# A change to a kernel

A Trainium2 kernel in Tile for eight cores. Each change is traced through the code before it is run; then its result is given, and at the end why.

## The inputs

From the reference program:

~~~python
D_MODEL = 1024
BATCH = 1
SEQ = 1024
DEPTH = 2
GRID_W = 64
CTX_LEN = 256
N_MIXERS = 4
N_A = (DEPTH + 3) // N_MIXERS
N_B = (DEPTH + 2) // N_MIXERS
N_C = (DEPTH + 1) // N_MIXERS
N_D = DEPTH // N_MIXERS
EPS = 1e-6
ROPE_THETA = 10000.0
Q_BLOCK = 128
D_RNN = 1280
RG_BLOCKS = 8
RG_BW = D_RNN // RG_BLOCKS
RG_CONV = 4
RG_CONV_LEFT = 2
RG_C = 8.0
NA_HEADS = 16
NA_DH = D_MODEL // NA_HEADS
NA_KR = 8
NA_KC = 16
GQA_HEADS = 16
GQA_KV = 4
GQA_GROUP = GQA_HEADS // GQA_KV
GQA_DH = D_MODEL // GQA_HEADS
DIFF_HEADS = 8
DIFF_DH = D_MODEL // (2 * DIFF_HEADS)
D_FF = 2816
FFN_CONV = 3
kernel_name = 'hybrid_interleaved_diffusion_trunk'
~~~

## The kernel

This version passes the check below. Parts that the changes do not touch are left out, as marked.

~~~python
import numpy as np
import concourse.bass as bass
from concourse import mybir
from concourse.libnrt import PhysicalAddress, get_dma_mask_from_physical, logical_to_physical_core_id
A = mybir.ActivationFunctionType
O = mybir.AluOpType
BF = mybir.dt.bfloat16
F32 = mybir.dt.float32
GROUPS = [list(range(8))]
ALL8 = ("core_a", "core_b", "hbm")
EPS = 1e-6
NEG = -1e30
def input_shard_spec():
    return {
        "x": (None, ALL8, None),
        "ctx": (None, ALL8, None),
        "rg_conv_w": (None, None, ALL8),
        "rg_conv_b": (None, ALL8),
        "rg_wa": (None, None, ALL8, None, None),
        "rg_wx": (None, None, ALL8, None, None),
        "rg_ba": (None, None, ALL8),
        "rg_bx": (None, None, ALL8),
# ... lines 23 to 25 left out
def kernel(tc, ins, outs):
# ... lines 27 to 44 left out
    ET = mybir.EngineType
    def behind(dmas, trig):
        for d in dmas:
            tc.add_manual_dep(d.ins, trig.ins.name, Sync, reason="load behind the send")
    def exchange(items):
        with tc.collective(replica_groups=GROUPS, shared_outs=[d for d, _, _, _ in items], sems=1) as cc:
            (recv,) = cc.sems
            inc = 0
            for d, s, key, pat in items:
                inc += cc.remote_dma_broadcast_einops(d, s, remote_sem=recv, **{key: pat})
            cc.wait_inc(recv, inc, acquire=[d for d, _, _, _ in items])
            return cc.last_trigger
    PIECES = ((0, 1), (1, 3), (3, 5), (5, 7), (7, 8))
    PIECE_OF = [0, 1, 1, 2, 2, 3, 3, 4]
    with ExitStack() as es0:
        es0.enter_context(tc.manual_schedule(engines={ET.PE, ET.Activation, ET.DVE}))
        def opener(es, name):
            pl = es.enter_context(tc.sbuf_pool(name=name, bufs=1, reuse_waits="tile"))
            return lambda shape, dt, name: pl.tile(shape, dt, name=name)
        def psum(name, bufs=2):
            return tc.psum_pool(name=name, bufs=bufs, reuse_waits="tile")
        t = opener(es0, "persist")
        wd = t([128, 22, 1024], BF, "wd")
        wup = t([128, 8, 704], BF, "wup")
        prm = t([128, 60], F32, "prm")
        rgA = t([128, 11], F32, "rgA")
        rgC = t([64, 11], F32, "rgC")
        ffp = t([128, 3, 16], F32, "ffp")
        rpbT = t([31, 30], BF, "rpbT")
        bias = t([128, 15, 64], BF, "bias")
        gb = t([128, 1024], BF, "gb")
        resid = t([128, 8, 160], F32, "resid")
        sc = t([128, 8, 2], BF, "sc")
        MT = (2, 4, 6)
        modmine = [t([128, n, 2], F32, "modm%d" % l) for l, n in enumerate(MT)]
        modevery = [t([128, 8, 2 * n], F32, "mode%d" % l) for l, n in enumerate(MT)]
        gsl = [t([128, 8, 2], F32, "gs%d" % i) for i in range(4)]
        zp = [t([128, 8 * (b - a) * 160], BF, "zp%d" % p) for p, (a, b) in enumerate(PIECES)]
        rrt = t([128, 2], F32, "rrt")
        rrall = t([128, 1280], F32, "rrall")
        rbs = t([128, 160], F32, "rbs")
        shb = t([128, 8, 2], BF, "shb")
        wsm = t([128, 3, 2], F32, "wsm")
        nbs = t([128, 3, 2, 2], F32, "nbs")
        beff = t([128, 3, 2, 2], F32, "beff")
        mhalf = t([128, 2], F32, "mhalf")
        mst = t([128, 2], F32, "mst")
        dgr = t([128, 160], F32, "dgr")
        identf = t([128, 128], F32, "identf")
        ident = t([128, 128], BF, "ident")
        onesf = t([128, 128], F32, "onesf")
        ones = t([128, 128], BF, "ones")
        qt = t([128, 1], F32, "qt")
        dsrc = t([128, 512], BF, "dsrc")
        nc.sync.dma_start(out=identf[:], in_=ident_d[:, :])
        esL0 = ExitStack()
        esE = ExitStack()
        tL = opener(esL0, "L0")
        hA = tL([128, 8, 160], BF, "hA")
        hC = tL([32, 8, 160], BF, "hC")
        hallA = tL([128, 8, 160], BF, "hallA")
        hallB = tL([128, 2, 160], BF, "hallB")
        woA = tL([128, 8, 1024], BF, "woA")
        woB = tL([128, 2, 1024], BF, "woB")
        win = tL([128, 8, 2, 160], BF, "win")
        wgA = tL([128, 2, 2, 160], BF, "wgA")
        wgB = tL([128, 2, 2, 160], BF, "wgB")
        winC = tL([128, 8, 128], BF, "winC")
        modw1 = tL([128, 8, 768], BF, "modw1")
        modwB = wd[:, 16:20].rearrange("p a (b n) -> p (a b) n", b=2)
        dgA = tL([128, 4, 128], BF, "dgA")
        dgC = tL([128, 4, 128], BF, "dgC")
        pvs = [tL([128 if i < 2 else 64, 4], F32, "pv%d" % i) for i in range(3)]
        maskt = tL([128, 64], F32, "maskt")
        jmat = tL([31, 128], BF, "jmat")
        jmf = tL([31, 128], F32, "jmf")
        ffrows = tL([16, 352], BF, "ffrows")
        rprow = tL([30, 31], BF, "rprow")
        tE = opener(esE, "early")
        xin = tE([128, 1024], BF, "xin")
        cin = tE([32, 1024], BF, "cin")
        crow = tE([16, 128], BF, "crow")
        rows = tE([44, 128], BF, "rows")
        rgrows = tE([11, 160], BF, "rgrows")
        modwA = tE([128, 8, 256], BF, "modwA")
        sqx = tE([128, 1024], BF, "sqx")
        sqc = tE([32, 1024], BF, "sqc")
        ssx = tE([128, 2], F32, "ssx")
        dgx = tE([128, 160], BF, "dgx")
        warm = tE([128, 1], F32, "warm")
        nc.scalar.dma_start(out=crow[0:8], in_=ins["c"][0].rearrange("(k p) -> k p", p=128))
        nc.scalar.dma_start(out=crow[8:16], in_=ins["c_ctx"][:].rearrange("(k p) -> k p", p=128))
        nc.scalar.dma_start(out=rows[0:16], in_=ins["norm1_g"][:, :].rearrange("l (k p) -> (l k) p", p=128))
        nc.scalar.dma_start(out=rows[16:32], in_=ins["norm2_g"][:, :].rearrange("l (k p) -> (l k) p", p=128))
        mw0 = ins["mod_w"][0].rearrange("(k p) n -> p k n", p=128)
        nc.scalar.dma_start(out=xin[:], in_=ins["x"][0])
        nc.scalar.dma_start(out=cin[:], in_=ins["ctx"][0])
        nc.sync.dma_start(out=modwA[:], in_=mw0[:, :, bass.ds(pid * 256, 256)])
        for a_, n_, o_, l_ in ((32, 2, 0, 0), (34, 4, 2048, 0), (38, 6, 0, 1)):
            nc.sync.dma_start(out=rows[a_:a_ + n_], in_=ins["mod_b"][l_, bass.ds(pid * (128 * n_) + o_, 128 * n_)].rearrange("(k p) -> k p", p=128))
        nc.gpsimd.dma_start(out=rgrows[0:4], in_=ins["rg_conv_w"][0])
        nc.gpsimd.dma_start(out=rgrows[4:5], in_=ins["rg_conv_b"][:, :])
        nc.gpsimd.dma_start(out=rgrows[5:7], in_=ins["rg_ba"][0])
        nc.gpsimd.dma_start(out=rgrows[7:9], in_=ins["rg_bx"][0])
        nc.gpsimd.dma_start(out=rgrows[9:11], in_=ins["rg_lam"][0])
        w3 = ins["rg_w_in"][0].rearrange("(k p) n -> p k n", p=128)
        nc.sync.dma_start(out=win[:, :, 0, :], in_=w3[:, :, bass.ds(pid * 160 + 1280, 160)])
        nc.sync.dma_start(out=win[:, :, 1, :], in_=w3[:, :, bass.ds(pid * 160, 160)])
        nc.vector.memset(wgB[:], 0.0)
        for g, nm in enumerate(("rg_wa", "rg_wx")):
            nc.sync.dma_start(out=wgA[:, g], in_=ins[nm][0, :, 0, 0:128].rearrange("d p n -> p d n"))
            nc.sync.dma_start(out=wgB[0:32, g], in_=ins[nm][0, :, 0, 128:160].rearrange("d p n -> p d n"))
        nc.vector.memset(warm[:], 0.0)
        nc.scalar.activation(warm[:], warm[:], A.Silu)
        nc.vector.memset(onesf[:], 1.0)
        nc.vector.memset(ones[:], 1.0)
        nc.vector.memset(mst[:], 1.0)
        nc.vector.memset(mhalf[:], -0.5)
        nc.vector.memset(qt[:], 0.25 + 2.0 ** -24)
        nc.gpsimd.memset(dsrc[:], 0.0)
        nc.vector.tensor_copy(ident[:], identf[:])
        def md(l, mi):
            i, first = (2, 0) if l else ((0, 0) if mi < 2 else (1, 2))
            e = modevery[i][:].rearrange("p r (j c) -> p (r j) c", c=2)
            return e[:, (mi - first) * 8:(mi - first) * 8 + 8]
        def gains(l, which):
            base, mi = ((0, 1), (16, 4))[which]
            for cnd in range(2):
                nc.vector.scalar_tensor_tensor(gsl[2 * l + which][:, :, cnd], md(l, mi)[:, :, cnd], 1.0, prm[:, base + 8 * l:base + 8 * l + 8], O.add, O.mult)
        def mod_mm(ps, modw, i):
            for j in range(MT[i]):
                for k in range(8):
                    nc.tensor.matmul(ps[:, 2 * j:2 * j + 2], modw[:, k, j * 128:(j + 1) * 128], sc[:, k, :], start=(j == 0 and k == 0), stop=(k == 7), skip_group_check=True)
        def mod_send(i, ps):
            mine, every, n = modmine[i], modevery[i], MT[i]
            o = (32, 34, 38)[i]
            for cnd in range(2):
                nc.vector.tensor_tensor(mine[:, :, cnd], ps[:, 0:2 * n].rearrange("p (j c) -> p j c", c=2)[:, :, cnd], prm[:, o:o + n], O.add)
            return exchange([(every[:], mine[:].rearrange("p j c -> p (j c)"), "repeat", "R p f -> S p R f")])
        def zpv(p, nt):
            n = PIECES[p][1] - PIECES[p][0]
            return zp[p][:, 0:8 * n * nt].rearrange("p (r k t) -> p r k t", r=8, k=n)
        def parts(nt):
            return ((0, 0, 128), (1, 128, 160))[:1 if nt == 128 else 2]
        def square(pool, m, nt):
            sq = pool.tile([128, 160], BF, name="sq", bufs=4)
            nc.scalar.activation(sq[:, 0:nt], resid[:, m, 0:nt], A.Square)
            return sq
        def sq_mm(ss, sq, m, nt):
            nc.tensor.matmul(ss[:, 0:1], sq[:, 0:128], ones[:, 0:1], start=(m == 0), stop=(m == 7), skip_group_check=True)
            if nt == 160:
                nc.tensor.matmul(ss[0:32, 1:2], sq[:, 128:160], ones[:, 0:1], start=False, stop=(m == 7), skip_group_check=True)
        def dummies(ps, n, rhs=None):
            for _ in range(n):
                nc.tensor.matmul(ps[:, 0:512], ident[:], dsrc[:] if rhs is None else rhs, start=True, stop=True)
        def rstd(ss, nt):
            for n, c in ((128, 0), (32, 1))[:1 if nt == 128 else 2]:
                nc.vector.tensor_scalar(mst[0:n, c:c + 1], ss[0:n, c:c + 1], 1.0 / 1024, EPS, O.mult, O.add)
            w = 1 if nt == 128 else 2
            nc.gpsimd.tensor_tensor(rrt[:, 0:w], mst[:, 0:w], mhalf[:, 0:w], O.pow)
        def rstd_rows(ss, rb, nt):
            nc.vector.tensor_scalar(dgr[:, 0:128], identf[:], rrt[:, 0:1], None, O.mult)
            if nt == 160:
                nc.vector.tensor_scalar(dgr[0:32, 128:160], identf[0:32, 0:32], rrt[0:32, 1:2], None, O.mult)
            nc.tensor.matmul(rb[:, 0:128], onesf[:], dgr[:, 0:128], start=True, stop=True)
            if nt == 160:
                nc.tensor.matmul(rb[:, 128:160], onesf[0:32, :], dgr[0:32, 128:160], start=True, stop=True)
        def z_norm(pool, rb, p, nt):
            a, b = PIECES[p]
            zt = pool.tile([128, 2, nt], F32, name="zt", bufs=3)
            nc.vector.tensor_tensor(zt[:, 0:b - a], resid[:, a:b, 0:nt], rb[:, 0:nt].unsqueeze(1).broadcast_to([128, b - a, nt]), O.mult)
            return zt
        def z_mod(pool, zt, gs, shift, p, nt):
            a, b = PIECES[p]
            z = pool.tile([128, 2, nt], BF, name="zm", bufs=5)
            for k in range(a, b):
                for cnd, lo, hi in parts(nt):
                    i = k - a
                    if k % 2 == 0:
                        nc.scalar.activation(z[:, i, lo:hi], zt[:, i, lo:hi], A.Identity, bias=shift[:, k, cnd:cnd + 1], scale=gs[:, k, cnd:cnd + 1])
                    else:
                        nc.vector.tensor_scalar(z[:, i, lo:hi], zt[:, i, lo:hi], gs[:, k, cnd:cnd + 1], shift[:, k, cnd:cnd + 1], O.mult, O.add)
            return z[:, 0:b - a]
        def z_send(zs, nt):
            outs_ = [zpv(p, nt) for p in range(5)]
            with tc.collective(replica_groups=GROUPS, shared_outs=outs_, sems=5) as cc:
                incs = [cc.remote_dma_broadcast_einops(outs_[p], zs[p], remote_sem=cc.sems[p], repeat="R p k f -> S p R k f") for p in range(5)]
                for p in range(5):
                    cc.wait_inc(cc.sems[p], incs[p], acquire=[outs_[p]])
                return cc.last_trigger
        def boundary(pool, pp, ss, gs, shift, nt):
            dm = pp.tile([128, 512], F32, name="sm")
            dummies(dm, 4)
            rb = ss[:, 8:168]
            rstd(ss, nt)
            rstd_rows(ss, rb, nt)
            dummies(dm, 11)
            zs = []
            for p in range(5):
                zt = z_norm(pool, rb, p, nt)
                zs.append(z_mod(pool, zt, gs, shift, p, nt))
            return z_send(zs, nt)
        def zchunk(c, k, nt=160):
            p = PIECE_OF[k]
            z = zpv(p, nt)
            if c < 2:
                return z[:, 4 * c:4 * c + 4, k - PIECES[p][0], 0:128]
            return z[:, :, k - PIECES[p][0], 128:160]
        def pchunk(ps, c, rows_=slice(0, 128)):
            if c < 2:
                return ps[rows_, c, :].rearrange("p (r t) -> p r t", t=128)
            return ps[rows_, 2, 0:256].rearrange("p (r t) -> p r t", t=32)
        def flat(ps, rows_=slice(0, 128)):
            return ps[rows_].rearrange("p a b -> p (a b)")
        def proj(pp, specs, nt=160, mid=None):
            pss = [pp.tile([128, 3, 512], F32, name="big") for _ in specs]
# ... lines 261 to 271 left out
        def out_proj(pp, pool, phases, gate, nt, gs=None, between=None):
            ps0 = pp.tile([128, 3, 512], F32, name="big")
            ps1 = pp.tile([128, 3, 512], F32, name="big")
            ss = pp.tile([128, 512], F32, name="sm")
            def o(m):
                ps = (ps0, ps1)[m % 2]
                if m < 6:
                    return ps[:, m // 2, 0:nt]
                return ps[:, 0, 160:160 + nt]
# ... lines 281 to 290 left out
            for m in range(8):
                for i, (lhs, rhs) in enumerate(terms):
                    nc.tensor.matmul(o(m), lhs(m), rhs, start=(i == 0 and nph == 1), stop=(i == len(terms) - 1), skip_group_check=True)
                for cnd, a, b in parts(nt):
                    nc.vector.scalar_tensor_tensor(resid[:, m, a:b], o(m)[:, a:b], gate[:, m, cnd:cnd + 1], resid[:, m, a:b], O.mult, O.add)
                if gs is not None:
                    p = PIECE_OF[m]
                    if m == PIECES[p][0]:
                        zs.append(pool.tile([128, 2, nt], BF, name="zm", bufs=5))
# ... lines 300 to 310 left out
        def rra(nt):
            return rrall[:, 0:8 * nt].rearrange("p (r t) -> p r t", r=8)
        def rstd_send(ss, nt):
            rstd(ss, nt)
            def rest():
                rb = ss[:, 8:168]
                rstd_rows(ss, rb, nt)
                nc.vector.tensor_copy(rbs[:, 0:nt], rb[:, 0:nt])
                return exchange([(rra(nt), rbs[:, 0:nt], "repeat", "R p f -> S p R f")])
            return rest
        def up_shift(l, ps):
            nc.scalar.activation(shb[:], md(l, 3), A.Copy)
            for j, m in enumerate((128, 128, 96)):
                for gv in range(2):
                    o = (j * 2 + gv) * 2
                    for k in range(8):
                        nc.tensor.matmul(ps[0:m, o:o + 2], wup[:, k, gv * 352 + j * 128:gv * 352 + j * 128 + m], shb[:, k, :], start=(k == 0), stop=(k == 7), skip_group_check=True)
            for m, js in ((128, slice(0, 2)), (96, slice(2, 3))):
                nc.scalar.activation(nbs[0:m, js], ps[0:m, 0:12].rearrange("p (j g c) -> p j g c", j=3, g=2)[:, js], A.Copy, scale=-1.0)
        def up_bias(l):
            for m, js in ((128, slice(0, 2)), (96, slice(2, 3))):
                f = ffp[0:m].rearrange("p j (g l i) -> p j g l i", g=2, l=2)[:, js, :, l]
                wsum, nb = wsm[0:m, js], nbs[0:m, js]
                nc.vector.tensor_tensor(wsum, f[:, :, :, 0], f[:, :, :, 1], O.add)
                nc.vector.tensor_tensor(wsum, wsum, f[:, :, :, 2], O.add)
                for cnd in range(2):
                    be = beff[0:m, js, :, cnd]
                    nc.vector.tensor_tensor(be, nb[:, :, :, cnd], wsum, O.mult)
                    nc.vector.tensor_tensor(be, f[:, :, :, 3], be, O.subtract)
        esN = ExitStack()
        npl = esN.enter_context(tc.sbuf_pool(name="nrm", bufs=1, reuse_waits="tile"))
        with psum("ps0", 1) as pp:
            tpb = pp.tile([128, 1024], BF, name="tpb")
            psmod = pp.tile([128, 512], F32, name="psmod")
            zps = [pp.tile([128, 512], F32, name="zps%d" % i) for i in range(3)]
            xt = pp.tile([128, 8, 256], BF, name="xt")
            psd = pp.tile([128, 512], F32, name="psd")
            nc.tensor.transpose(tpb[:, 64:80], crow[:], ident[0:16, 0:16])
            nc.scalar.activation(sc[:, :, 0], tpb[:, 64:72], A.Silu)
            nc.scalar.activation(sc[:, :, 1], tpb[:, 72:80], A.Silu)
            nc.scalar.activation(sqx[:], xin[:], A.Square, accum_out=ssx[:, 0:1])
            nc.vector.scalar_tensor_tensor(sqc[:], cin[:], 1.0, cin[:], O.mult, O.mult, accum_out=ssx[0:32, 1:2])
            rstd(ssx, 160)
            nc.vector.tensor_scalar(dgx[:, 0:128], ident[:], rrt[:, 0:1], None, O.mult)
            nc.vector.tensor_scalar(dgx[0:32, 128:160], ident[0:32, 0:32], rrt[0:32, 1:2], None, O.mult)
            for k in range(8):
                nc.tensor.transpose(xt[:, k, 0:128], xin[:, k * 128:(k + 1) * 128], ident[:])
                nc.tensor.transpose(xt[:, k, 128:160], cin[:, k * 128:(k + 1) * 128], ident[0:32, 0:32])
            nc.tensor.transpose(tpb[:, 0:44], rows[:], ident[0:44, 0:44])
            nc.vector.tensor_copy(prm[:, 0:44], tpb[:, 0:44])
            mod_mm(psmod, modwA, 0)
            mod_send(0, psmod)
            def zn(k):
                return zps[k // 3][:, (k % 3) * 160:(k % 3) * 160 + 160]
            for k in range(8):
                nc.tensor.matmul(zn(k)[:, 0:128], xin[:, k * 128:(k + 1) * 128], dgx[:, 0:128], start=True, stop=True, skip_group_check=True)
                nc.tensor.matmul(zn(k)[:, 128:160], cin[:, k * 128:(k + 1) * 128], dgx[0:32, 128:160], start=True, stop=True, skip_group_check=True)
            nc.tensor.transpose(tpb[:, 96:107], rgrows[:, 0:128], ident[0:11, 0:11])
            nc.tensor.transpose(tpb[0:32, 112:123], rgrows[:, 128:160], ident[0:11, 0:11])
# ... lines 370 to 373 left out
            gains(0, 0)
            zs = []
            for a_, b_ in PIECES:
                z = npl.tile([128, 2, 160], BF, name="zm", bufs=5)
                for k in range(a_, b_):
                    for cnd, lo, hi in parts(160):
                        g, sh = gsl[0][:, k, cnd:cnd + 1], md(0, 0)[:, k, cnd:cnd + 1]
                        if k in (2, 4, 6):
                            nc.scalar.activation(z[:, k - a_, lo:hi], zn(k)[:, lo:hi], A.Identity, bias=sh, scale=g)
                        else:
                            nc.vector.tensor_scalar(z[:, k - a_, lo:hi], zn(k)[:, lo:hi], g, sh, O.mult, O.add)
                zs.append(z[:, 0:b_ - a_])
            trig = z_send(zs, 160)
            nc.vector.tensor_copy(rgA[:], tpb[:, 96:107])
            nc.vector.tensor_copy(rgC[:], tpb[0:64, 112:123])
        loads = []
        for gv in range(2):
            for l in range(2):
                b = gv * 8 + l * 4
                loads.append(nc.sync.dma_start(out=ffrows[b:b + 3], in_=ins["ffn_conv_w"][l, :, bass.ds(pid * 352 + gv * 2816, 352)]))
                loads.append(nc.sync.dma_start(out=ffrows[b + 3:b + 4], in_=ins["ffn_conv_b"][l:l + 1, bass.ds(pid * 352 + gv * 2816, 352)]))
        loads.append(nc.sync.dma_start(out=rprow[:], in_=ins["na_rpb"][0].rearrange("h r c -> (h r) c")))
        loads.append(nc.sync.dma_start(out=gb[:], in_=ins["final_g"][:].unsqueeze(0).broadcast_to([128, 1024])))
        loads.append(nc.sync.dma_start(out=modwB, in_=mw0[:, :, bass.ds(pid * 512 + 2048, 512)]))
        loads.append(nc.sync.dma_start(out=maskt[:], in_=mask_d[:, :]))
        loads.append(nc.sync.dma_start(out=jmf[:], in_=jm_d[:, :]))
        loads.append(nc.sync.dma_start(out=modw1[:], in_=ins["mod_w"][1].rearrange("(k p) n -> p k n", p=128)[:, :, bass.ds(pid * 768, 768)]))
        wo3 = ins["rg_w_out"][0].rearrange("(r c) n -> c r n", r=8)
        for h in range(2):
            loads.append(nc.sync.dma_start(out=woA[:, h * 4:h * 4 + 4], in_=wo3[0:128, h * 4:h * 4 + 4]))
        for j in range(2):
            for r in range(8):
                loads.append(nc.sync.dma_start(out=woB[r * 16:(r + 1) * 16, j], in_=wo3[128 + 16 * j:144 + 16 * j, r]))
        def load_up(l):
            u3 = ins["ffn_w_up"][l].rearrange("(k p) n -> p k n", p=128)
            return [nc.sync.dma_start(out=wup[:, :, gv * 352:(gv + 1) * 352], in_=u3[:, :, bass.ds(pid * 352 + gv * 2816, 352)]) for gv in range(2)]
        def load_down(l, js):
            d3 = ins["ffn_w_down"][l].rearrange("(r c) n -> c r n", r=8)
            out = [nc.sync.dma_start(out=wd[:, j * 8 + h * 4:j * 8 + h * 4 + 4], in_=d3[j * 128:j * 128 + 128, h * 4:h * 4 + 4]) for j in js if j < 2 for h in range(2)]
            for r in range(8 if 2 in js else 0):
                out.append(nc.sync.dma_start(out=wd[r * 16:(r + 1) * 16, 16:22], in_=d3[256:352, r].rearrange("(i q) n -> q i n", q=16)))
            return out
        loads += load_up(0)
        behind(loads, trig)
        esN.close()
        esE.close()
        esP = ExitStack()
        pp = esP.enter_context(psum("psrg"))
        with tc.sbuf_pool(name="rg", bufs=1, reuse_waits="tile") as rp:
            r_ = lambda shape, dt, name: rp.tile(shape, dt, name=name)
            nc.gpsimd.memset(winC[:, :, 64:128], 0.0)
            for h in range(2):
                nc.gpsimd.tensor_copy(winC[:, :, h * 32:(h + 1) * 32], win[:, :, h, 128:160])
            nc.gpsimd.memset(dgC[:], 0.0)
            for k in range(4):
                nc.vector.tensor_scalar(dgA[:, k], ident[:], rgA[:, k:k + 1], None, O.mult)
                nc.vector.tensor_scalar(dgC[0:32, k, 0:32], ident[0:32, 0:32], rgC[0:32, k:k + 1], None, O.mult)
            def softplus_neg(lam, n, name):
                e = r_([n, 2], F32, name + "e")
                f = r_([n, 2], F32, name + "f")
                nc.vector.tensor_scalar(e[:], lam, -1.0, None, O.mult)
                nc.vector.tensor_scalar(f[:], e[:], 0.0, None, O.max)
                nc.vector.tensor_tensor(e[:], e[:], lam, O.min)
                return e, f
            spA, spAf = softplus_neg(rgA[:, 9:11], 128, "spa")
            spC, spCf = softplus_neg(rgC[:, 9:11], 64, "spc")
            for e in (spA, spC):
                nc.scalar.activation(e[:], e[:], A.Exp)
            for e in (spA, spC):
                nc.scalar.activation(e[:], e[:], A.Ln, bias=1.0)
            for e, f in ((spA, spAf), (spC, spCf)):
                nc.vector.tensor_tensor(e[:], e[:], f[:], O.add)
            for i in range(3):
                srcs = [(slice(0, 128), rgA, spA, i)] if i < 2 else [(slice(0, 32), rgC, spC, 0), (slice(32, 64), rgC, spC, 1)]
                for rs, rg, sp, d in srcs:
                    nc.vector.tensor_scalar(pvs[i][rs, 0:1], rg[rs, 5 + d:6 + d], 0.5, None, O.mult)
                    nc.vector.tensor_scalar(pvs[i][rs, 1:2], rg[rs, 7 + d:8 + d], 0.5, None, O.mult)
                    nc.vector.tensor_scalar(pvs[i][rs, 2:3], sp[rs, d:d + 1], -4.0, None, O.mult)
                    nc.vector.tensor_scalar(pvs[i][rs, 3:4], sp[rs, d:d + 1], -8.0, None, O.mult)
            uA = r_([128, 1028], BF, "uA")
            uAc = r_([128, 260], BF, "uAc")
            uC = r_([128, 1028], BF, "uC")
            uCc = r_([128, 260], BF, "uCc")
            for uu, n in ((uA, 1024), (uAc, 256), (uC, 1024), (uCc, 256)):
                nc.gpsimd.memset(uu[:, 0:2], 0.0)
                nc.gpsimd.memset(uu[:, n + 2:n + 4], 0.0)
            warmt = r_([128, 1], F32, "warmt")
            nc.gpsimd.memset(warmt[:], 0.0)
            gA = r_([128, 1280], BF, "gA")
            xA = r_([128, 1280], BF, "xA")
            xC = r_([128, 1280], BF, "xC")
            nc.gpsimd.memset(xC[32:64], 0.0)
            nc.gpsimd.memset(xC[64:128], 0.0)
            def gate_branch():
                ps = pp.tile([128, 3, 512], F32, name="big")
                for c in range(3):
                    for k in range(8):
                        nc.tensor.matmul(pchunk(ps, c), win[:, k, 1, 0:128], zchunk(c, k), start=(k == 0), stop=(k == 7))
                return ps
            psA, psC = proj(pp, [(lambda k: win[:, k, 0, 0:128], 128, 3), (lambda k: winC[:, k, :], 128, 3)])
            nc.scalar.activation(uA[:, 2:1026], flat(psA)[:, 0:1024], A.Copy)
            nc.scalar.activation(uAc[:, 2:258], flat(psA)[:, 1024:1280], A.Copy)
            nc.scalar.activation(warmt[:], warmt[:], A.Tanh)
            nc.vector.tensor_copy(uC[:, 2:1026], flat(psC)[:, 0:1024])
            nc.vector.tensor_copy(uCc[:, 2:258], flat(psC)[:, 1024:1280])
            for u, uc, dg, m, bs, dst in ((uA, uAc, dgA, 128, rgA, xA), (uC, uCc, dgC, 32, rgC, xC)):
                ps = pp.tile([128, 3, 512], F32, name="big")
                for c in range(3):
                    n = 512 if c < 2 else 256
                    for k in range(4):
                        rhs = u[:, c * 512 + k:c * 512 + k + 512] if c < 2 else uc[:, k:k + 256]
                        nc.tensor.matmul(ps[:, c, 0:n], dg[:, k, :], rhs, start=(k == 0), stop=(k == 3))
                nc.scalar.activation(dst[0:m], flat(ps, slice(0, m))[:, 0:1280], A.Identity, bias=bs[0:m, 4:5])
            def rev(x, c):
                if c < 2:
                    return x[:, 512 - c * 512:1024 - c * 512][:, ::-1]
                return x[:, 1024:1280][:, ::-1]
            un = {}
            def gate_mm(i, g, part):
                if part == 0:
                    un[i, g] = pp.tile([128, 3, 512], F32, name="big")
                ps = un[i, g]
                for c in range(3):
                    n = 512 if c < 2 else 256
                    if i < 2:
                        todo = [(slice(0, 128), i, slice(0, 128), xA[:, c * 512:c * 512 + n], xC[:, c * 512:c * 512 + n])]
                    else:
                        todo = [(slice(0, 32), 0, slice(128, 160), xA[:, c * 512:c * 512 + n], xC[:, c * 512:c * 512 + n]),
                                (slice(32, 64), 1, slice(128, 160), rev(xA, c), rev(xC, c))]
                    for rs, d, co, ra, rc in todo:
                        if part == 0:
                            nc.tensor.matmul(ps[rs, c, 0:n], wgA[:, g, d, co], ra, start=True, stop=False)
                        else:
                            nc.tensor.matmul(ps[rs, c, 0:n], wgB[:, g, d, co], rc, start=False, stop=True)
                return ps
            def gate_r(i, sq):
                m = 128 if i < 2 else 64
                v = pvs[i]
                tr = rp.tile([128, 1280], F32, name="tr", bufs=3)
                a = r_([m, 1280], F32, "a%d" % i)
                for part in range(2):
                    gate_mm(i, 0, part)
                nc.scalar.activation(tr[0:m], flat(un[i, 0], slice(0, m))[:, 0:1280], A.Tanh, bias=v[:, 0:1], scale=0.5)
                nc.scalar.activation(a[:], tr[0:m], A.Exp, bias=v[:, 2:3], scale=v[:, 2:3])
                sq.tensor_tensor(tr[0:m], a[:], a[:], O.mult)
                un[i] = [a, None, m, tr]
            def gate_i_mm(i):
                for part in range(2):
                    gate_mm(i, 1, part)
            def gate_i(i):
                m = 128 if i < 2 else 64
                b = r_([m, 1280], BF, "b%d" % i)
                nc.scalar.activation(b[:], flat(un[i, 1], slice(0, m))[:, 0:1280], A.Tanh, bias=pvs[i][:, 1:2], scale=0.5)
                un[i][1] = b
            def gate_b(i):
                m, b = un[i][2], un[i][1]
                nc.vector.scalar_tensor_tensor(b[:], b[:], 1.0, (xA if i < 2 else xC)[0:m], O.add, O.mult)
            def root(i):
                a, b, m, tr = un[i]
                mu = rp.tile([128, 1280], BF, name="mu", bufs=2)[0:m]
                nc.scalar.activation(mu, tr[0:m], A.Sqrt, bias=qt[0:m], scale=-0.25)
                un[i] = [a, b, m, mu]
            def scan(i):
                a, b, m, mu = un[i]
                nc.vector.tensor_tensor(b[:], b[:], mu, O.mult)
                s = b
                if i == 1:
                    nc.vector.tensor_tensor_scan(s[:, 1024:1280][:, ::-1], a[:, 1024:1280][:, ::-1], b[:, 1024:1280][:, ::-1], 0.0, O.mult, O.add)
                    nc.vector.tensor_tensor_scan(s[:, 0:1024][:, ::-1], a[:, 0:1024][:, ::-1], b[:, 0:1024][:, ::-1], s[:, 1024:1025], O.mult, O.add)
                else:
                    nc.vector.tensor_tensor_scan(s[:, 1024:1280], a[:, 1024:1280], b[:, 1024:1280], 0.0, O.mult, O.add)
                    nc.vector.tensor_tensor_scan(s[:, 0:1024], a[:, 0:1024], b[:, 0:1024], s[:, 1279:1280], O.mult, O.add)
                return s
            gate_r(0, nc.vector)
            gate_i_mm(0)
            gate_i(0)
            gate_b(0)
            gate_r(2, nc.gpsimd)
            gate_i_mm(2)
            for a_, b_ in ((0, 1024), (1024, 1280)):
                nc.gpsimd.tensor_copy(xC[32:64, a_:b_], xC[0:32, a_:b_][:, ::-1])
            gate_i(2)
            gate_b(2)
            root(0)
            root(2)
            s0 = scan(0)
            sC = scan(2)
            for a_, b_ in ((0, 1024), (1024, 1280)):
                nc.vector.tensor_tensor(xC[32:64, a_:b_], sC[0:32, a_:b_], sC[32:64, a_:b_][:, ::-1], O.add)
            gate_r(1, nc.vector)
            gate_i_mm(1)
            gate_i(1)
            gate_b(1)
            nc.gpsimd.tensor_copy(jmat[:], jmf[:])
            psmB = pp.tile([128, 512], F32, name="sm")
            mod_mm(psmB, modwB, 1)
            psm1 = pp.tile([128, 512], F32, name="sm")
            mod_mm(psm1, modw1, 2)
            mod_send(1, psmB)
            mod_send(2, psm1)
            psG = gate_branch()
            root(1)
            nc.scalar.activation(gA[:], flat(psG)[:, 0:1280], A.Gelu_apprx_tanh)
            for uu, n in ((uC, 1024), (uCc, 256)):
                nc.scalar.activation(uu[32:64, 2:n + 2], uu[32:64, 2:n + 2], A.Gelu_apprx_tanh)
            s1 = scan(1)
            nc.vector.tensor_tensor(s0[:], s0[:], s1[:], O.add)
            nc.vector.tensor_tensor(hA[:, :, 0:128], s0[:, 0:1024].rearrange("p (s t) -> p s t", t=128), gA[:, 0:1024].rearrange("p (s t) -> p s t", t=128), O.mult)
            nc.vector.tensor_tensor(hA[:, :, 128:160], s0[:, 1024:1280].rearrange("p (s t) -> p s t", t=32), gA[:, 1024:1280].rearrange("p (s t) -> p s t", t=32), O.mult)
            nc.vector.tensor_tensor(hC[:, :, 0:128], xC[32:64, 0:1024].rearrange("p (s t) -> p s t", t=128), uC[32:64, 2:1026].rearrange("p (s t) -> p s t", t=128), O.mult)
            nc.vector.tensor_tensor(hC[:, :, 128:160], xC[32:64, 1024:1280].rearrange("p (s t) -> p s t", t=32), uCc[32:64, 2:258].rearrange("p (s t) -> p s t", t=32), O.mult)
            exchange([(hallA[:], hA[:], "rearrange", "R p S f -> S p R f")])
            exchange([(hallB[:, 0], hC[0:16], "rearrange", "R q S f -> S (R q) f"),
                      (hallB[:, 1], hC[16:32], "rearrange", "R q S f -> S (R q) f")])
            tp4 = pp.tile([128, 1024], BF, name="sm")
            for j, m in enumerate((128, 128, 96)):
                nc.tensor.transpose(tp4[0:m, j * 16:(j + 1) * 16], ffrows[:, j * 128:j * 128 + m], ident[0:16, 0:16])
            nc.tensor.transpose(tp4[0:31, 64:94], rprow[:], ident[0:30, 0:30])
            nc.scalar.activation(ffp[:, 0:2].rearrange("p a b -> p (a b)"), tp4[:, 0:32], A.Copy)
            nc.scalar.activation(ffp[0:96, 2], tp4[0:96, 32:48], A.Copy)
            nc.scalar.activation(rpbT[:], tp4[0:31, 64:94], A.Copy)
            pbs = []
            for hk in range(2):
                pb = pp.tile([128, 32, 16], F32, name="sm")
                for k in range(32):
                    for h in range(2):
                        nc.tensor.matmul(pb[h * 64:(h + 1) * 64, k, 0:15], jmat[:, 63 - 32 * hk - k:127 - 32 * hk - k], rpbT[:, h * 15:(h + 1) * 15], start=True, stop=True)
                pbs.append(pb)
            dm = pp.tile([128, 3, 512], F32, name="big")
            up_shift(0, dm[:, 1])
            dummies(dm[:, 0], 8, s1[:, 0:512])
            for hk in range(2):
                nc.vector.tensor_tensor(bias[:, :, hk * 32:(hk + 1) * 32].rearrange("p d k -> p k d"), pbs[hk][:, :, 0:15],
                                        maskt[:, hk * 32:(hk + 1) * 32].unsqueeze(2).broadcast_to([128, 32, 15]), O.add)
            for l, w in ((0, 1), (1, 0), (1, 1)):
                gains(l, w)
            with tc.sbuf_pool(name="nm0", bufs=1, reuse_waits="tile") as npl0:
                terms = [((lambda m, r=r: woA[:, r, m * 128:(m + 1) * 128]), hallA[:, r, :]) for r in range(8)]
                terms += [((lambda m, j=j: woB[:, j, m * 128:(m + 1) * 128]), hallB[:, j, :]) for j in range(2)]
                ss, trig = out_proj(pp, npl0, [terms], md(0, 2), 160, gs=gsl[1])
                up_bias(0)
                mid = rstd_send(ss, 160)
        esL0.close()
        esL1 = ExitStack()
        t1 = opener(esL1, "L1")
        nin = t1([128, 8, 3, 128], BF, "nin")
        nout = t1([128, 8, 1024], BF, "nout")
        qb = t1([128, 16, 128], BF, "qb")
        kT = t1([128, 1280], BF, "kT")
        vs = t1([128, 10, 128], BF, "vs")
        ao = t1([128, 1024], BF, "ao")
        oall = t1([128, 8, 128], BF, "oall")
        zcx = t1([128, 8, 256], BF, "zcx")
        vso = t1([128, 7, 128], BF, "vso")
        bqk = t1([128, 4], F32, "bqk")
        bvb = t1([128, 2, 128], F32, "bvb")
        rrT = t1([128, 2], F32, "rrT")
        shn = t1([128, 8, 2], BF, "shn")
        rtev = t1([128, 8, 2], F32, "rtev")
        n3 = ins["na_w_in"][0].rearrange("(k p) n -> p k n", p=128)
        nc.gpsimd.memset(qb[:], 0.0)
        def ffn(l, nt, fp, pp, mid, gs=None):
            nch = 3 if nt == 160 else 2
            tot = 8 * nt
            segs = [(0, 1024), (1024, 1280)][:nch - 1]
            actall = [fp.tile([128, 8, nt], BF, name="actall%d" % j, bufs=1) for j in range(2)]
            actlast = fp.tile([128, 6, nt], BF, name="actlast", bufs=1)
            done, sgs = {}, {}
            def evac(j, m, gv, ps):
                w = lambda i: ffp[0:m, j, gv * 8 + l * 4 + i:gv * 8 + l * 4 + i + 1]
                u = fp.tile([128, 1284], BF, name="u", bufs=3)
                y = fp.tile([128, 1280], BF, name="y")
                p0 = fp.tile([128, 1280], BF, name="p0")
                fl = flat(ps, slice(0, m))
                for c, (a, b) in enumerate(segs):
                    o, n, t_ = a + 2 * c, b - a, (128, 32)[c]
                    nc.vector.tensor_copy(u[0:m, o:o + n + 2:n + 1], nbs[0:m, j, gv, c:c + 1].broadcast_to([m, 2]))
                    nc.vector.tensor_tensor(u[0:m, o + 1:o + 1 + n].rearrange("p (r t) -> p r t", t=t_), fl[:, a:b].rearrange("p (r t) -> p r t", t=t_), rra(nt)[0:m, :, 128 * c:128 * c + t_], O.mult)
                for c, (a, b) in enumerate(segs):
                    o, n = a + 2 * c, b - a
                    nc.scalar.activation(y[0:m, a:b], u[0:m, o + 1:o + 1 + n], A.Identity, bias=beff[0:m, j, gv, c:c + 1], scale=w(1))
                    nc.scalar.activation(p0[0:m, a:b], u[0:m, o:o + n], A.Identity, scale=w(0))
                done[j, gv] = (u, y, p0, w(2), m)
            def finish(j, gv):
                u, y, p0, w2, m = done[j, gv]
                nc.vector.tensor_tensor(y[0:m, 0:tot], y[0:m, 0:tot], p0[0:m, 0:tot], O.add)
                yo = fp.tile([128, 1280], BF, name="yo", bufs=3)
                for c, (a, b) in enumerate(segs):
                    o, n = a + 2 * c, b - a
                    nc.vector.scalar_tensor_tensor(yo[0:m, a:b], u[0:m, o + 2:o + 2 + n], w2, y[0:m, a:b], O.mult, O.add)
                if gv == 0:
                    sg = fp.tile([128, 1280], BF, name="sg")
                    nc.scalar.activation(sg[0:m, 0:tot], yo[0:m, 0:tot], A.Silu)
                    sgs[j] = sg
                    return
                sg = sgs[j]
                ac = fp.tile([128, 8, nt], BF, name="ac")
                nc.vector.tensor_tensor(ac[0:m, :, 0:128], sg[0:m, 0:1024].rearrange("p (s t) -> p s t", t=128), yo[0:m, 0:1024].rearrange("p (s t) -> p s t", t=128), O.mult)
                if nt == 160:
                    nc.vector.tensor_tensor(ac[0:m, :, 128:160], sg[0:m, 1024:1280].rearrange("p (s t) -> p s t", t=32), yo[0:m, 1024:1280].rearrange("p (s t) -> p s t", t=32), O.mult)
                if j < 2:
                    exchange([(actall[j][:], ac[:], "rearrange", "R p S f -> S p R f")])
# ... lines 676 to 688 left out
            def term(i):
                return (lambda m: wd[:, i, m * 128:(m + 1) * 128]), (actall[i // 8][:, i % 8] if i < 16 else actlast[:, i - 16])
            return out_proj(pp, fp, [[term(i) for i in range(8)], [term(i) for i in range(8, 16)], [term(i) for i in range(16, 22)]], md(l, 5), nt, gs=gs)
        with tc.sbuf_pool(name="ff0", bufs=2, reuse_waits="tile") as fp:
            def mid0():
                trig = mid()
                loads = [nc.sync.dma_start(out=nin[:, :, i, :], in_=n3[:, :, bass.ds(pid * 128 + i * 1024, 128)]) for i in range(3)]
                behind(load_down(0, (0, 1, 2)) + loads, trig)
            ss, _ = ffn(0, 160, fp, pp, mid0, gs=gsl[2])
# ... lines 698 to 702 left out
            pb = pp.tile([128, 512], F32, name="sm")
# ... lines 704 to 712 left out
            def mid1():
                trig = mid()
                behind([nc.sync.dma_start(out=nout[:], in_=ins["na_w_out"][0].rearrange("(r p) n -> p r n", p=128))] + load_up(1) + load_down(1, (0, 1, 2)), trig)
            psq, psk = proj(pp, [((lambda k, i=i: nin[:, k, i, :]), 128, 2 + i) for i in range(2)], mid=mid1)
            for k in range(8):
                nc.gpsimd.tensor_copy(zcx[:, k].rearrange("p (r t) -> p r t", t=32), zchunk(2, k))
            rr = rra(160)
            qk = fp.tile([128, 1280], BF, name="y")
            kk_ = fp.tile([128, 1280], BF, name="p0")
# ... lines 722 to 728 left out
            for g, n in ((0, 4), (4, 4), (8, 2)):
                ps = pp.tile([128, 512], F32, name="sm")
# ... lines 731 to 735 left out
                for tt in range(g, g + n):
                    nc.vector.scalar_tensor_tensor(vs[:, tt], ps[:, (tt - g) * 128:(tt - g + 1) * 128], (rtev[:, tt, 0:1] if tt < 8 else rrT[:, tt - 8:tt - 7]), bvb[:, tt // 8], O.mult, O.add)
            nc.gpsimd.tensor_copy(vso[0:64, 0:7], vs[64:128, 0:7])
            nc.gpsimd.tensor_copy(vso[64:128, 0:7], vs[0:64, 1:8])
        esP.close()
        with tc.sbuf_pool(name="at", bufs=3, reuse_waits="tile") as ap_, psum("psat") as pp:
            st = {}
            mone = ap_.tile([128, 1], F32, name="mone", bufs=1)
            nc.gpsimd.memset(mone[:], -1.0)
            def scores(r):
                rs = min(max(r - 4, 0), 8)
                dr0 = rs - r + 7
                sps = pp.tile([128, 1024], F32, name="sps")
                nc.tensor.matmul(sps[:, 0:512], ident[:], bias[:, dr0:dr0 + 8, :].rearrange("p a b -> p (a b)"), start=True, stop=False)
                nc.tensor.matmul(sps[:, 0:512], qb[:, r, :], kT[:, rs * 64:rs * 64 + 512], start=False, stop=True)
                nc.tensor.matmul(sps[:, 512:768], qb[:, r, :], kT[:, 1024:1280], start=True, stop=True)
                st[r] = [rs, sps]
            def row_max(r):
                rs, sps = st[r]
                nmx = ap_.tile([128, 1], F32, name="nmx")
                nc.vector.tensor_reduce(nmx[:], sps[:, 0:768], mybir.AxisListType.X, O.max, negate=True)
                st[r].append(nmx)
            def expo(r):
                rs, sps, nmx = st[r]
                sm = ap_.tile([128, 2], F32, name="smx")
                p_ = ap_.tile([128, 6, 128], BF, name="pev")
                nc.scalar.activation(p_[:].rearrange("p a b -> p (a b)"), sps[:, 0:768], A.Exp, bias=nmx[:], accum_out=sm[:, 0:1])
                vt = vso if rs % 2 else vs
                tiles = [(vt, rs // 2 + i, i) for i in range(4)] + [(vs, 8, 4), (vs, 9, 5)]
                st[r] = [p_, sm, tiles]
            def inv(r):
                p_, sm, tiles = st[r]
                rinv = ap_.tile([128, 1], F32, name="rinv")
                nc.gpsimd.tensor_tensor(rinv[:], sm[:, 0:1], mone[:], O.pow)
                dg = ap_.tile([128, 128], BF, name="dg")
                nc.gpsimd.tensor_scalar(dg[:], ident[:], rinv[:], None, O.mult)
                st[r] = [p_, dg, tiles]
            def flip(r):
                p_, dg, tiles = st[r]
                n = len(tiles)
                pts = ap_.tile([128, 7, 128], BF, name="pts")
                nd = 3
                pt0 = pp.tile([128, 512], F32, name="pt", bufs=3)
                pt1 = pp.tile([128, 512], F32, name="pt", bufs=3)
                for _, _, i in tiles:
                    o = pt0[:, i * 128:(i + 1) * 128] if i < nd else pt1[:, (i - nd) * 128:(i - nd + 1) * 128]
                    nc.tensor.matmul(o, p_[:, i, :], dg[:], start=True, stop=True)
                st[r] = [pts, tiles, pt0, pt1, nd]
            def evac(r):
                pts, tiles, pt0, pt1, nd = st[r]
                n = len(tiles)
                nc.vector.tensor_copy(pts[:, 0:nd].rearrange("p a b -> p (a b)"), pt0[:, 0:nd * 128])
                nc.scalar.activation(pts[:, nd:n].rearrange("p a b -> p (a b)"), pt1[:, 0:(n - nd) * 128], A.Copy)
                st[r] = [pts, tiles]
            pav = None
            def values(r):
                nonlocal pav
                pts, tiles = st[r]
                if r % 4 == 0:
                    pav = pp.tile([128, 512], F32, name="pav", bufs=1)
                for e, (vt, j, i) in enumerate(tiles):
                    nc.tensor.matmul(pav[:, (r % 4) * 128:(r % 4 + 1) * 128], vt[:, j, :], pts[:, i, :], start=(e == 0), stop=(e == len(tiles) - 1))
            def out_evac(r):
                if r % 4 == 3:
                    for h in range(2):
                        hs = slice(h * 64, (h + 1) * 64)
                        dst, src = ao[hs, (r - 3) * 64:(r + 1) * 64].rearrange("p (r q) -> p r q", q=64), pav[hs].rearrange("p (r q) -> p r q", q=128)[:, :, hs]
                        if r % 8 == 7:
                            nc.vector.tensor_copy(dst, src)
                        else:
                            nc.scalar.activation(dst, src, A.Copy)
# ... lines 807 to 829 left out
        with tc.sbuf_pool(name="ff1", bufs=2, reuse_waits="tile") as fp, psum("psff1") as pp:
            up_shift(1, pp.tile([128, 512], F32, name="sm"))
# ... lines 832 to 836 left out
            om = fp.tile([128, 1024], BF, name="om", bufs=1)
            tpf = [pp.tile([128, 3, 512], F32, name="big") for _ in range(2)]
            for k in range(8):
                nc.tensor.transpose(tpf[k // 4][:, 0, (k % 4) * 128:(k % 4 + 1) * 128], resid[:, k, 0:128], identf[:])
            FIN = ((0, 256), (256, 512), (512, 1024))
# ... lines 842 to 856 left out
            for h, (a, b) in enumerate(FIN):
                nc.sync.dma_start(out=outs[0][0].rearrange("(r p) n -> p r n", p=128)[:, :, a:b], in_=og[h])
        esL1.close()
~~~

## The check

Each version is built for the chip and then run in the instruction-level simulator with its race detector on. The run must end, and the outputs must be finite and agree with the reference within bounds. A version can fail by a data race, a semaphore race, a deadlock, NaN or inf, wrong values, a read of memory that it has not written, or a refusal by the build. The simulator fills memory that was never written with NaN and refuses most reads of bytes that still belong to an earlier tile. Tile gives a tile its slot at its first write; tiles of one tag take their slots in the order in which the code first writes them, while other ready work may be reordered; a deadlock over slots is found when the kernel is built.

## Change 1, to the kernel above

~~~diff
--- before.py
+++ after.py
@@ -136,9 +136,9 @@
         nc.scalar.dma_start(out=crow[8:16], in_=ins["c_ctx"][:].rearrange("(k p) -> k p", p=128))
         nc.scalar.dma_start(out=rows[0:16], in_=ins["norm1_g"][:, :].rearrange("l (k p) -> (l k) p", p=128))
         nc.scalar.dma_start(out=rows[16:32], in_=ins["norm2_g"][:, :].rearrange("l (k p) -> (l k) p", p=128))
+        nc.sync.dma_start(out=xin[:], in_=ins["x"][0])
+        nc.sync.dma_start(out=cin[:], in_=ins["ctx"][0])
         mw0 = ins["mod_w"][0].rearrange("(k p) n -> p k n", p=128)
-        nc.scalar.dma_start(out=xin[:], in_=ins["x"][0])
-        nc.scalar.dma_start(out=cin[:], in_=ins["ctx"][0])
         nc.sync.dma_start(out=modwA[:], in_=mw0[:, :, bass.ds(pid * 256, 256)])
         for a_, n_, o_, l_ in ((32, 2, 0, 0), (34, 4, 2048, 0), (38, 6, 0, 1)):
             nc.sync.dma_start(out=rows[a_:a_ + n_], in_=ins["mod_b"][l_, bass.ds(pid * (128 * n_) + o_, 128 * n_)].rearrange("(k p) -> k p", p=128))
@@ -462,6 +462,7 @@
             gA = r_([128, 1280], BF, "gA")
             xA = r_([128, 1280], BF, "xA")
             xC = r_([128, 1280], BF, "xC")
+            fC = r_([64, 1280], BF, "fC")
             nc.gpsimd.memset(xC[32:64], 0.0)
             nc.gpsimd.memset(xC[64:128], 0.0)
             def gate_branch():
@@ -559,7 +560,7 @@
             s0 = scan(0)
             sC = scan(2)
             for a_, b_ in ((0, 1024), (1024, 1280)):
-                nc.vector.tensor_tensor(xC[32:64, a_:b_], sC[0:32, a_:b_], sC[32:64, a_:b_][:, ::-1], O.add)
+                nc.vector.tensor_tensor(fC[32:64, a_:b_], sC[0:32, a_:b_], sC[32:64, a_:b_][:, ::-1], O.add)
             gate_r(1, nc.vector)
             gate_i_mm(1)
             gate_i(1)
@@ -580,8 +581,8 @@
             nc.vector.tensor_tensor(s0[:], s0[:], s1[:], O.add)
             nc.vector.tensor_tensor(hA[:, :, 0:128], s0[:, 0:1024].rearrange("p (s t) -> p s t", t=128), gA[:, 0:1024].rearrange("p (s t) -> p s t", t=128), O.mult)
             nc.vector.tensor_tensor(hA[:, :, 128:160], s0[:, 1024:1280].rearrange("p (s t) -> p s t", t=32), gA[:, 1024:1280].rearrange("p (s t) -> p s t", t=32), O.mult)
-            nc.vector.tensor_tensor(hC[:, :, 0:128], xC[32:64, 0:1024].rearrange("p (s t) -> p s t", t=128), uC[32:64, 2:1026].rearrange("p (s t) -> p s t", t=128), O.mult)
-            nc.vector.tensor_tensor(hC[:, :, 128:160], xC[32:64, 1024:1280].rearrange("p (s t) -> p s t", t=32), uCc[32:64, 2:258].rearrange("p (s t) -> p s t", t=32), O.mult)
+            nc.vector.tensor_tensor(hC[:, :, 0:128], fC[32:64, 0:1024].rearrange("p (s t) -> p s t", t=128), uC[32:64, 2:1026].rearrange("p (s t) -> p s t", t=128), O.mult)
+            nc.vector.tensor_tensor(hC[:, :, 128:160], fC[32:64, 1024:1280].rearrange("p (s t) -> p s t", t=32), uCc[32:64, 2:258].rearrange("p (s t) -> p s t", t=32), O.mult)
             exchange([(hallA[:], hA[:], "rearrange", "R p S f -> S p R f")])
             exchange([(hallB[:, 0], hC[0:16], "rearrange", "R q S f -> S (R q) f"),
                       (hallB[:, 1], hC[16:32], "rearrange", "R q S f -> S (R q) f")])
~~~

### Trace

1. The diff, hunk by hunk.
 - Hunk 1 moves the loads of `xin` and `cin` from `nc.scalar` to `nc.sync`, ahead of `modwA`.
 - Hunk 2 adds `fC = r_([64, 1280], BF, "fC")`, a new tag in pool `rg` (bufs=1).
 - Hunk 3 sends the sum of `sC` halves to `fC[32:64]` instead of `xC[32:64]`.
 - Hunk 4 makes both `hC` products read `fC[32:64]`.

2. Hunk 1: does any reader lose its order? `xin` is read by the Square, the transposes and the `zn` matmuls; `cin` has like readers. Tile derives the waits from tile accesses, whichever queue issues the load. Both loads are plain, without cast (bf16 tiles; the input dtype declaration is not printed), and the Trainium skill counts SP and ACT alike as hardware descriptor queues. 128 rows give 16 engines, 32 rows also 16. The destinations are disjoint from the others. This closes.

3. Hunks 3 and 4: who writes what is read? Trip one writes `fC[32:64, 0:1024]`, trip two `fC[32:64, 1024:1280]`. The reads are 0:1024 viewed as (8,128) and 1024:1280 as (8,32). Every byte read is written first, on the same engine, with Tile's dependency. Rows 0:32 of `fC` are never written and never read.

4. Operand rules. `fC[32:64]` and `uC[32:64]` both start in quadrant 1, as `xC[32:64]` did, so the products do not mix input quadrants. The sum reads `sC[0:32]` and `sC[32:64]`, two SBUF inputs in different quadrants, as it did before; Tile makes later vector instructions that could hang wait for it. The output quadrant is unchanged.

5. Does `xC` lose a needed write? After the sum, `gate_r(1)` and `gate_i_mm(1)` run `gate_mm` with i=1, reading all 128 rows of `xC` against `wgB[:, g, 1, co]`. Rows 32:64 now hold the reversed copy from `nc.gpsimd.tensor_copy(xC[32:64, a_:b_], ...)`, finite and written. `wgB` has zeros below row 32 from its memset. The product adds zero either way, so the values hold.

6. Does the new tile fit? The peak includes `nm0`, because `with tc.sbuf_pool(name="nm0"...)` is opened inside `rg`, with `L0` and `persist` still live; `early` and `nrm` are closed. Bytes per partition, rounded to 32 per tile:
 - persist: wd 45056, wup 11264, zp 20480, resid 5120, rrall 5120, gb 2048, bias 1920, dsrc 1024, rbs and dgr 1280, four identity/ones tiles 1536, modevery 768, gsl 256, the remaining small tiles 1120. Total 96992.
 - L0: hA, hC, hallA 7680; hallB 640; woA 16384; woB 4096; win 5120; wgA, wgB 2560; winC 2048; modw1 12288; dgA, dgC 2048; ffrows 704; jmf 512; maskt, jmat 512; pvs and rprow 160. Total 54752.
 - rg before: u tiles 5248; gA, xA, xC 7680; tr 3 × 5120 = 15360; a0..a2 15360; b0..b2 7680; mu 2 × 2560 = 5120; softplus and warmt 160. Total 56608.
 The three make 208352.

7. `nm0` holds `zm`, [128, 2, 160] BF with bufs=5: 5 × 640 = 3200. The `square` helper's `sq` tag would add 4 × 320 = 1280, though its call in `out_proj` lies in the left-out lines. Before the change: 208352 + 3200 = 211552, or 212832 with `sq`. The Trainium skill gives 224 KiB active less 16 KiB descriptor scratch, about 208 KiB = 212992. The passing kernel fits, with 1440 or 160 bytes to spare.

8. `fC` costs 1280 × 2 = 2560 bytes; its 64 rows still take that range on every partition. After: 214112 without `sq`, 215392 with it. Both exceed 212992, by 1120 or 2400. Could `fC` share a slot? Its name is a fresh tag in a bufs=1 pool, and no other tile carries it, so it takes its own 2560 bytes. Could `rg` be gone when `nm0` opens? The indentation keeps `nm0` within the `rg` block. Rounding cannot save it: padding over all the small tiles comes to well under 1120 bytes.

9. Weighing. The data flow of all four hunks holds, with every `fC` byte written before its read. The space sum does not: it passes the limit on every schedule, at build. The remaining doubt is that the skill states the limit as approximate. The forecast is a refusal for lack of SBUF space when `nm0` is opened or laid out.

Verdict before the run: the build refuses it (chance of passing: 20 in 100).

### Result

The version was refused by the build.

~~~text
ValueError: Not enough space for pool "nm0" with 4.375 kb per partition, max_allocated=0 in MemoryType.SB. There was 1.875 kb per partition left
Pool allocated at kernel.py:611
~~~

## Trying a fix

Steps 7 and 8 found it: pool `nm0` asks 4.375 kb, 4480 bytes, `zm` plus `sq`, and 1.875 kb, 1920 bytes, is left. The shortage of 2560 bytes is exactly `fC`. It can take a slot of `mu`, whose tiles of 2560 bytes are dead after `scan(0)` and `scan(2)`.

~~~diff
--- before.py
+++ after.py
@@ -463,5 +463,4 @@
             xA = r_([128, 1280], BF, "xA")
             xC = r_([128, 1280], BF, "xC")
-            fC = r_([64, 1280], BF, "fC")
             nc.gpsimd.memset(xC[32:64], 0.0)
             nc.gpsimd.memset(xC[64:128], 0.0)
@@ -560,4 +559,5 @@
             s0 = scan(0)
             sC = scan(2)
+            fC = rp.tile([128, 1280], BF, name="mu", bufs=2)
             for a_, b_ in ((0, 1024), (1024, 1280)):
                 nc.vector.tensor_tensor(fC[32:64, a_:b_], sC[0:32, a_:b_], sC[32:64, a_:b_][:, ::-1], O.add)
~~~

The pool shrinks by 2560 bytes, so `nm0` should fit with exactly 0 bytes spare, as before the change. The `mu` tag now has four tiles on two slots, first written by `root(0)`, `root(2)`, the sum and `root(1)`. The first two are last read in `scan(0)` and `scan(2)`, ahead of the sum, so `fC` may live until the `hC` products while `root(1)` takes the other slot. No cycle of slots appears; a hidden fault in the moved loads is unlikely. Chance of passing: 91 in 100.

The patched version passed the check.

The run confirms that the pools fit with `fC` in a slot of `mu`, and that the four hunks then pass together; no hunk was tested alone, and the patched version was not run on a chip. The patch cures the fault for the check. It gives up no part of the change and adds no wait of note: the square that `root(1)` reads already follows the sum on the vector engine. No other printed place needs mending.

## Why change 1 failed

The deciding rule, that pools open together must fit in the partition, comes from the message: `nm0` opens inside `rg`, with `L0` and `persist` still live. In the base kernel the sum went into `xC[32:64]`, at no cost in space. That protected the `nm0` line, since without `fC` the space left was exactly what the pool asks for.

On a chip. The build refuses this version, so no program exists and nothing reaches a chip.

The trace in hindsight. The forecast was right; steps 6 to 8 decided it. The message settles the open doubt whether `sq` counts, which rested on left-out `out_proj` lines: 4.375 kb fits only with it. A recount of the tables in step 6 again gives 208352.

Step 7 is false at "1440 or 160 bytes to spare": the message gives 1920 + 2560 − 4480 = 0. Step 8 is false at "by 1120 or 2400": the shortfall is 4480 − 1920 = 2560. Both used 212992 as the limit; with the trace's own sums the message implies 208352 + 2560 + 1920 = 212832. The queue move, operand and `xC` steps reached no run in the refused version. The patched version keeps the queue move, the writes and reads of `fC[32:64]` and the reversed copy in `xC[32:64]`, and it passed, as steps 2 to 5 expect.

To carry over. When a change adds a tile under a new tag to an SBUF pool, add up all the SBUF pools open together at each `sbuf_pool` that opens while that pool is open, counting each tag's largest tile times its bufs and ignoring how few partitions the tile names.
